# A change to a kernel

A Trainium2 kernel in raw Bass. Each change is traced through the code before it is run; then its result is given, and at the end why.

## The inputs

From the reference program:

~~~python
D_MODEL = 1024
BATCH = 1
SEQ = 512
DEPTH = 1
DEC_BATCH = 1
DEC_SEQ = 32
PAST_LEN = 512
CHUNK = 64
Q_BLOCK = 128
EPS = 1e-6
NEG = -1e30
H_A = 8
DK_A = 64
DV_A = 2 * DK_A
H_B = 8
DK_B = 64
DV_B = 64
N_BUCKETS = 32
MAX_DIST = 128
N_BRANCH = 2
N_KEYS = 128
N_EXPERTS = N_KEYS * N_KEYS
PEER_HEADS = 8
PEER_TOPK = 16
D_QUERY = 256
PEER_BLOCK = 256
QA_W = H_A * 2 * DK_A
KA_W = H_A * 2 * DK_A
VA_W = H_A * DV_A
QB_W = H_B * DK_B
KB_W = H_B * DK_B
VB_W = H_B * DV_B
F_W = H_B
G_W = N_BRANCH * D_MODEL
PROJ_WIDTH = QA_W + KA_W + VA_W + QB_W + KB_W + VB_W + F_W + G_W
kernel_name = "diff_fox_peer_streaming_encoder_step"
_drawn_inputs = setup_inputs
def setup_inputs(seed: int = 0) -> dict:
    key = jax.random.key(seed)
    ks = jax.random.split(key, 26)
    f32 = jnp.float32
    def nrm(k, shape, scale):
        return jax.random.normal(k, shape, f32) * scale
    return {
        "x_prompt": nrm(ks[0], (BATCH, SEQ, D_MODEL), 1.0),
        "x_sample": nrm(ks[1], (DEC_BATCH, DEC_SEQ, D_MODEL), 1.0),
        "cache_a_k": nrm(ks[2], (DEPTH, DEC_BATCH, PAST_LEN, H_A, 2, DK_A), 1.0),
        "cache_a_v": nrm(ks[3], (DEPTH, DEC_BATCH, PAST_LEN, H_A, DV_A), 1.0),
        "cache_b_k": nrm(ks[4], (DEPTH, DEC_BATCH, PAST_LEN, H_B, DK_B), 1.0),
        "cache_b_v": nrm(ks[5], (DEPTH, DEC_BATCH, PAST_LEN, H_B, DV_B), 1.0),
        "cache_b_logf": jax.nn.log_sigmoid(3.0 + nrm(ks[6], (DEPTH, DEC_BATCH, PAST_LEN, H_B), 0.5)),
        "rel_bias": nrm(ks[7], (N_BUCKETS, H_A), 0.5),
        "w_in": nrm(ks[8], (DEPTH, D_MODEL, PROJ_WIDTH), D_MODEL ** -0.5),
        "b_f": 3.0 + nrm(ks[9], (DEPTH, H_B), 0.5),
        "lam_q1": nrm(ks[10], (DEPTH, DK_A), 0.1),
        "lam_k1": nrm(ks[11], (DEPTH, DK_A), 0.1),
        "lam_q2": nrm(ks[12], (DEPTH, DK_A), 0.1),
        "lam_k2": nrm(ks[13], (DEPTH, DK_A), 0.1),
        "subln_g": 1.0 + nrm(ks[14], (DEPTH, DV_A), 0.05),
        "w_pa": nrm(ks[15], (DEPTH, VA_W, D_MODEL), VA_W ** -0.5),
        "w_pb": nrm(ks[16], (DEPTH, VB_W, D_MODEL), VB_W ** -0.5),
        "w_o": nrm(ks[17], (DEPTH, D_MODEL, D_MODEL), D_MODEL ** -0.5),
        "norm1_g": 1.0 + nrm(ks[18], (DEPTH, D_MODEL), 0.05),
        "norm2_g": 1.0 + nrm(ks[19], (DEPTH, D_MODEL), 0.05),
        "peer_wq": nrm(ks[20], (DEPTH, D_MODEL, PEER_HEADS * D_QUERY), D_MODEL ** -0.5),
        "peer_subkeys": nrm(ks[21], (DEPTH, PEER_HEADS, 2, N_KEYS, D_QUERY // 2), (D_QUERY // 2) ** -0.5),
        "peer_u": nrm(ks[22], (DEPTH, N_EXPERTS, D_MODEL), D_MODEL ** -0.5),
        "peer_v": nrm(ks[23], (DEPTH, N_EXPERTS, D_MODEL), PEER_HEADS ** -0.5),
        "final_g": 1.0 + nrm(ks[24], (D_MODEL,), 0.05),
    }
def setup_inputs(seed=0):
    import zlib
    import numpy as np
    out = dict(_drawn_inputs(seed))
    spreads = {}
    factors = {'cache_b_logf': 4.621, 'lam_q1': 6.36}
    for name, (base, spread) in spreads.items():
        noise = np.random.default_rng([zlib.crc32(name.encode()), seed]).standard_normal(out[name].shape)
        drawn = base * np.exp(spread * noise) if base else spread * noise
        out[name] = __import__('jax').numpy.asarray(drawn.astype(out[name].dtype))
    for name, factor in factors.items():
        out[name] = (out[name] * factor).astype(out[name].dtype)
    return out
~~~

## The kernel

This version passes the check below. Parts that the changes do not touch are left out, as marked.

~~~python
import math
from contextlib import ExitStack
import concourse.bass as bass
import numpy as np
from concourse import mybir
F32 = mybir.dt.float32
I32 = mybir.dt.int32
U32 = mybir.dt.uint32
ALU = mybir.AluOpType
ACT = mybir.ActivationFunctionType
AX = mybir.AxisListType
P = 128
D = 1024
KT = D // P
SEQ = 512
DEC = 32
PAST = 512
NTOK = SEQ + DEC
TILES = 5
HEADS = 8
# ... lines 21 to 29 left out
TOPK = 16
WIDE_ROWS = 4
PAIRS = WIDE_ROWS * TOPK + (TOPK - WIDE_ROWS) * WIDE_ROWS
SLOTS = HEADS * TOPK
# ... lines 34 to 36 left out
WBUFS = 3
RING = 8
BLOCK = 4
HALF = BLOCK // 2
DIAGS = 9
STAGES = 3
# ... lines 43 to 48 left out
TOPS = [(t, half) for t in range(TILES) for half in range(2 if t in SPLIT or t == JOINT else 1)]
# ... lines 50 to 70 left out
ZSTAGES = 4
# ... lines 72 to 74 left out
def rows_of(t):
    return P if t < TILES - 1 else DEC
# ... lines 77 to 90 left out
PACKS = 4
S_NORM, S_TURN = 1 + PACKS + 1, 2 + PACKS + 1
# ... lines 93 to 97 left out
def weight_items(event):
    what, i, p = event
    if what == "project":
# ... lines 101 to 110 left out
def weight_of(event):
    what, i, p = event
    if what == "project":
# ... lines 114 to 118 left out
    if i == JOINT or what == "sample":
# ... lines 120 to 147 left out
def make_plan():
    plan = [("norm_h", 0, 0), ("turn_h", 0, 0), ("lambdas", 0, 0)]
    for i in range(HEADS):
        plan += [("project", 0, GROUP_ITEMS[i]), ("toeplitz", i, 0)]
    behind = {0: [("bias", 0, 0)], 1: [("norm_h", 1, 0), ("load_x", 2, 0)], 6: [("turn_h", 1, 0), ("mask", 0, 0)]}
    for n, i in enumerate(GROUP_ITEMS[HEADS:]):
        plan += [("project", 0, i)] + behind.get(n, [])
    gates, queries, keys = ([("project", g, i) for i in items]
# ... lines 156 to 167 left out
    for t in range(JOINT):
        ahead = [("project", 1, i) for i in KEY_ITEMS[EARLY:]] if t == 0 else []
        if t == 1:
            ahead = [("project", KEPT_Q, i) for i in QUERY_ITEMS] + [("project", KEPT, i) for i in GATE_ITEMS]
        ahead += [("front", t + 1, p) for p in range(YPROJ)]
        if t + 1 == JOINT:
            ahead += [("sample", TILES - 1, p) for p in range(S_TURN + 1)]
        ahead += [("front", t + 1, p) for p in range(YPROJ, PIECES)]
        late = OPENING if t else 0
        parts = [[]] * late + spread(ahead, weight_of, SLOTS // HALF - FINISHED - late)
        if t == 0:
            plan.append(parts[0].pop(0))
        for b in range(SLOTS // HALF):
            plan.append(("experts", t, b))
            if t == 1 and b == 0:
                plan.append(("load_h", KEPT, 0))
            if t and b == CLOSED:
                plan.append(("finish", t - 1, 0))
            plan += parts[b] if b < len(parts) else []
            if t in SPLIT and b in LATE_AT[t]:
                plan.append(("late_top", t, LATE_AT[t].index(b)))
    for b in range(SLOTS // HALF):
        plan.append(("experts", JOINT, b))
        if b == CLOSED:
            plan.append(("finish", JOINT - 1, 0))
        if 2 <= b < 2 + 2 * 11 and b % 2 == 0:
            plan.append(("late_top", JOINT, b // 2 - 1))
        if 26 <= b < 26 + 3 * 11 and b % 3 == 2:
            plan.append(("sample_top", TILES - 1, (b - 26) // 3))
        if b == 6:
            plan.append(("pack", TILES - 1, 0))
    for b in range(SLOTS // 4 // HALF):
        plan.append(("experts", TILES - 1, b))
        if b == CLOSED:
            plan.append(("finish", JOINT, 0))
    return plan + [("finish", TILES - 1, 0)]
def cols_of_group(g):
    return sum(rows_of(t) for t in (GROUPS[g] if g < len(GROUPS) else GATE_GROUPS[g] if g in GATE_GROUPS else QUERY_GROUPS[g]))
def units_of(g, i):
    kind = PROJ[i][0]
    if kind == "f":
        return [(0,)]
    if kind in ("va", "vb"):
        return [GROUPS[g][j:j + 2] for j in range(0, len(GROUPS[g]), 2)]
    return [(0, 1)] if g in (0, 4) else [(0,), (1,)]
PLAN = make_plan()
UNITS, SAVES, SAVED_BY = {}, {}, []
_n = 0
for _what, _g, _i in PLAN:
    if _what == "project":
        UNITS[_g, _i], SAVES[_g, _i] = _n, len(SAVED_BY)
        _n += len(units_of(_g, _i))
        SAVED_BY += [_g] * len(units_of(_g, _i)) if PROJ[_i][0] in ("qa", "qb", "g") else []
        UNITS[_g, CHUNKS], SAVES[_g, CHUNKS] = _n, len(SAVED_BY)
WEIGHTS = [item for event in PLAN for item in weight_items(event)]
def landed_counts():
    count, out = [0] * WBUFS, []
    for n, _ in enumerate(WEIGHTS):
        count[n % WBUFS] += 16
        out.append(count[n % WBUFS])
    return out
LANDED = landed_counts()
def beside():
    out, stage, at = {}, "attend", None
    last = max(n for n, event in enumerate(PLAN) if event[0] == "front")
    for n, (what, i, p) in enumerate(PLAN):
        if what == "experts":
            at = (i, p)
            out[at] = "opening" if i and p < OPENING else stage if n < last else "nothing"
# ... lines 237 to 243 stand in the diff
                stage = "turn"
            out[at] = stage
# ... lines 246 to 257 stand in the diff
ADDERS = adder_counts()
def maker_counts():
    counts, out, stage = {"scalar": 0, "vector": 0}, [], beside()
    for s, (adder, n) in enumerate(ADDERS):
        who = "scalar" if stage[s // SLOTS, s % SLOTS // HALF] == "route" else "vector"
        counts[who] += adder == "tensor"
        out.append((who, counts[who]))
    return out
MAKERS = maker_counts()
def v_adds(who, s):
    return max([count for name, count in ADDERS[:s] if name == who], default=0)
def bucket_table():
    half, exact = N_BUCKETS // 2, N_BUCKETS // 4
    rel = np.arange(REL) - 255
    n = np.abs(rel)
    nf = np.maximum(n, 1).astype(np.float32)
    large = exact + (np.log(nf / np.float32(exact)) / np.float32(math.log(MAX_DIST / exact))
                     * np.float32(half - exact)).astype(np.int32)
    bucket = np.where(rel > 0, half, 0) + np.where(n < exact, n, np.minimum(large, half - 1))
    hot = (np.arange(N_BUCKETS)[:, None] == bucket[None, :]).astype(np.float32)
    hot[half - 1] -= 1.0
    return hot
def decay_table():
    t = np.zeros((16, 12), np.float32)
    t[0:8, 0], t[8:16, 1] = -1.0, 1.0
    t[8:16, 2], t[0:8, 3] = 1.0, 1.0
    for r in range(16):
        t[r, 4 + 4 * (r % 2) + r % 8 // 2] = 1.0
    return t
class Pairs:
    def __init__(self, M):
        self.flat = M.rearrange("p (h n) -> p h n", n=PAIRS)
        self.wide = self.flat[:, :, 0:WIDE_ROWS * TOPK].rearrange("p h (a b) -> p h a b", b=TOPK)
        self.narrow = self.flat[:, :, WIDE_ROWS * TOPK:PAIRS].rearrange("p h (a b) -> p h a b", b=WIDE_ROWS)
class FrontArea:
    def __init__(self, M):
        self.oa = M[:, 0:1024]
        self.ob = M[:, 1024:1536]
        self.oaT = M[:, 1536:2560].rearrange("p (k q) -> p k q", k=8)
        self.obT = M[:, 2560:3072].rearrange("p (k q) -> p k q", k=4)
        self.prob = M[:, 1536:3712].rearrange("p (b n) -> p b n", b=4)
        self.aT = M[:, 3712:4736].rearrange("p (b n) -> p b n", b=2)
        self.gates = M[:, 3072:5120]
        self.sq = M[:, 3072:4096]
        self.mT = M[:, 0:1024].rearrange("p (k q) -> p k q", k=8)
        self.ybg = M[:, 1024:1152]
        self.xbT = M[:, 1536:2560].rearrange("p (k q) -> p k q", k=8)
        self.pqT = M[:, 3072:5120].rearrange("p (k q) -> p k q", k=16)
        self.sc = M[:, 0:2048].rearrange("p (k q) -> p k q", k=PC)
        self.cand = Pairs(M[:, 3072:3072 + HEADS * PAIRS])
        self.onehot = M[:, 0:2048].rearrange("p (s a) -> p s a", a=TOPK)
        self.top1 = M[:, 2048:2304].rearrange("p (k s) -> p k s", k=PC)
        self.ix1 = M[:, 2304:2560].bitcast(U32).rearrange("p (k s) -> p k s", k=PC)
        self.ixf = M[:, 2560:2816].rearrange("p (k s) -> p k s", k=PC)
        self.top2 = M[:, 2816:2944].rearrange("p (h s) -> p h s", h=HEADS)
        self.pos2 = M[:, 2944:3072].bitcast(U32)
        self.posf, self.pc = M[:, 2304:2432], M[:, 2816:2944]
        self.pa_u = self.posf.bitcast(U32)
        self.pab = M[:, 2432:2560]
        self.e12 = M[:, 2048:2304].rearrange("p (b s) -> p b s", b=2)
        self.gsh, self.gex = self.cand.flat[:, :, 0:TOPK], self.cand.flat[:, :, TOPK:2 * TOPK]
class HalfTop:
# ... lines 320 to 387 left out
def build(nc, d):
    with ExitStack() as ctx:
# ... lines 390 to 395 left out
        ring_all = sb("ring", [P, RING * 2 * D])
        ring = ring_all[:, :].rearrange("p (r n) -> p r n", r=RING)
# ... lines 398 to 400 left out
        va = sb("va", [P, TILES, HEADS * DVA])
        vb = sb("vb", [P, TILES, HEADS * DVB])
# ... lines 403 to 407 left out
        ident = sb("ident", [P, P])
# ... lines 409 to 419 left out
        vsum = sb("vsum", [P, D])
# ... lines 421 to 423 left out
        idx = sb("idx", [P, 2, SLOTS], I32)
        stage = sb("stage", [P, STAGES, BLOCK], I32)
        gw = sb("gw", [P, 2, SLOTS])
        dots = sb("dots", [P, RING])
        gel = sb("gel", [P, RING])
        gelw = sb("gelw", [P, RING])
        diag = sb("diag", [P, DIAGS, P])
# ... lines 431 to 435 left out
        sstat = sb("sstat", [P, 16])
# ... lines 437 to 444 left out
        ones_g, cscan_g = (vsum[0:16, i * most:(i + 1) * most] for i in range(2))
# ... lines 446 to 460 left out
        xs = va[xs_rows, TILES - 1, :]
        xbs = qT[xs_rows, 0:D]
        tops = {(JOINT, half): JointTop(F, half) for half in range(2)}
        tops[TILES - 1, 0] = SampleTop(F, qT[:, D:D + 4 * P])
# ... lines 465 to 476 left out
        acc = psum("acc", 1024)
        w_landed = [sem(f"w_landed{i}") for i in range(WBUFS)]
        w_used = sem("w_used")
        x_landed = [sem(f"x_landed{t}") for t in range(TILES)]
# ... lines 481 to 490 left out
        ssq_sum = sem("ssq_sum")
# ... lines 492 to 549 left out
        row_landed = [sem(f"row_landed{r}") for r in range(RING)]
        seeded = sem("seeded")
        dotted = sem("dotted")
        gelued = sem("gelued")
        coef_set = sem("coef_set")
        gel_weighed = sem("gel_weighed")
        diag_scaled = sem("diag_scaled")
        v_added = sem("v_added")
        v_added_dve = sem("v_added_dve")
        coefd_set = sem("coefd_set")
        adders = {"tensor": v_added, "vector": v_added_dve}
        acc_read = sem("acc_read")
        y_ready = sem("y_ready")
        summed = sem("summed")
# ... lines 564 to 567 left out
        zt_all = [nc.dram_tensor(f"zt{t}", (P, 28, rows_of(t)), F32, kind="Internal").ap() for t in (0, TILES - 1)]
        zt_mid = nc.dram_tensor("zt_mid", (TILES - 2, P, 28, P), F32, kind="Internal").ap()
        h_kept = nc.dram_tensor("h_kept", (P, KT, n2), F32, kind="Internal").ap()
        zt_joint = nc.dram_tensor("zt_joint", (P, 16, WIDE), F32, kind="Internal").ap()
        zt = [zt_all[0]] + [zt_mid[t] for t in range(TILES - 2)] + [zt_all[1]]
# ... lines 573 to 615 left out
        def slots_of(t):
            return SLOTS if t < 4 else SLOTS // 4
        @block.sync
        def _(sp):
# ... lines 620 to 639 left out
            def load_cache():
# ... lines 641 to 644 left out
                load_q(sp, TILES - 1)
# ... lines 646 to 648 left out
            ahead_of_kept = PLAN[:PLAN.index(("project", KEPT_Q, QUERY_ITEMS[0]))]
# ... lines 650 to 653 left out
            for n, (kind, piece) in enumerate(WEIGHTS):
# ... lines 655 to 660 left out
                if n == WBUFS:
                    sp.dma_start(va[64:96, TILES - 1, :], d["norm2_g"].broadcast_to([32, D])).then_inc(rows_landed, 16)
                    sp.dma_start(va[96:128, TILES - 1, :], d["final_g"].rearrange("(o n) -> o n", o=1).broadcast_to([32, D])
# ... lines 664 to 675 left out
        def _(pool):
            nc.gpsimd.memset(ident[:, :], 0.0).then_inc(zeroed, 1)
# ... lines 678 to 686 left out
            nc.gpsimd.affine_select(out=ident[:, :], in_=ident[:, :], compare_op=ALU.not_equal, fill=1.0,
# ... lines 688 to 695 left out
            def gather(k, a, slot, waits):
                for who, value in waits:
                    pool.wait_ge(who, value)
                if waits:
                    pool.sem_inc(slot_free, 1)
                pool.indirect_dma_start(
                    out=ring[:, slot, :], out_offset=None, in_=d["uv"],
                    in_offset=bass.IndirectOffsetOnAxis(ap=stage[:, a, k:k + 1], axis=0),
                ).then_inc(row_landed[slot], 16)
            def experts(t, b, h):
                s0 = SLOTS * t + BLOCK * b
                q = s0 // BLOCK
                a = q % STAGES
                if b == SLOTS // BLOCK // 2 and h == 0 and (t, 1) in TOPS:
# ... lines 710 to 714 left out
                if h == 0:
                    if q >= STAGES:
                        pool.wait_ge(dotted, s0 - BLOCK * (STAGES - 1))
                    nc.gpsimd.tensor_copy(stage[:, a, :], idx[:, t % 2, BLOCK * b:BLOCK * b + BLOCK]
                                          ).then_inc(staged[a], 1)
                    pool.wait_ge(staged[a], q // STAGES + 1)
                for k in range(HALF * h, HALF * h + HALF):
                    s = s0 + k
                    waits = []
                    if s >= RING:
                        who, count = ADDERS[s - RING]
                        waits = [(dotted, s - RING + 1), (adders[who], count)]
                    gather(k, a, s % RING, waits)
# ... lines 728 to 731 left out
        def _(act):
            steps = [0]
            def step(ins):
                steps[0] += 1
                ins.then_inc(act_step, 1)
                act.wait_ge(act_step, steps[0])
# ... lines 738 to 742 left out
            def rms_root_(rows, a, b):
                norms[0] += 1
                act.wait_ge(ssq_mean, norms[0])
                nc.scalar.activation(sstat[rows, a:b], sst[rows, a:b], ACT.Sqrt).then_inc(rms_root, 1)
# ... lines 747 to 784 left out
            def keep_h(_, __):
                act.wait_ge(h_stored, 8 * TILES)
# ... lines 787 to 790 left out
            def project(g, i):
# ... lines 792 to 799 left out
                for m, unit in enumerate(units_of(g, i)):
# ... lines 801 to 818 left out
                    else:
# ... lines 820 to 824 left out
                        else:
                            b, turn = (SAVES[g, i] + m) % ZSTAGES, (SAVES[g, i] + m) // ZSTAGES
                            if turn:
# ... lines 828 to 834 left out
                    if kind in z_first:
# ... lines 836 to 844 left out
                        else:
                            act.dma_start(zt_mid[1:3, :, k0, :].rearrange("t p q -> p t q"),
                                          dst[:, 0, 0:2 * P].rearrange("p (t q) -> p t q", q=P)).then_inc(z_saved[b], 16)
                            act.dma_start(zt[TILES - 1][:, k0, :], dst[:, 0, 2 * P:n]).then_inc(z_saved[b], 16)
# ... lines 849 to 855 left out
            def attend(t, s):
# ... lines 857 to 871 left out
            def sample(p):
                t = TILES - 1
# ... lines 874 to 893 left out
                elif p == S_NORM:
# ... lines 895 to 913 left out
            def front(t, p):
# ... lines 915 to 920 left out
                elif ATTEND <= p < NORM_O:
                    attend(t, p - ATTEND)
# ... lines 923 to 948 left out
                        nc.scalar.activation(fa(t).xbT[:, 4 * half:4 * half + 4, 0:nq],
                                             bank[:, 0:4 * nq].rearrange("p (k q) -> p k q", k=4), ACT.Copy
                                             ).then_inc(xbT_stored, 1)
                    if t == JOINT:
                        act.wait_ge(xb_turned, 2 * t + 3)
                        nc.scalar.activation(fa(t).xbT[:, :, P:WIDE], banks(t)[0][:, 0:KT * DEC].rearrange("p (k q) -> p k q", k=KT),
                                             ACT.Copy).then_inc(xbT_stored, 1)
                elif QPROJ <= p < SCORE:
                    for f in (2 * (p - QPROJ), 2 * (p - QPROJ) + 1):
                        act.wait_ge(pq_mm, PC * t + f + 1)
                        nc.scalar.activation(fa(t).pqT[:, f, 0:cols_of(t)], banks(t)[f % 4][:, 0:cols_of(t)], ACT.Copy
                                             ).then_inc(pq_stored, 1)
                elif p == SCORE:
                    for q in range(4):
                        act.wait_ge(sc_mm, 4 * t + q + 1)
                        part = tops[t, q // 2].sc[0:nq, 4 * (q % 2):4 * (q % 2) + 4, :] if (t, 1) in TOPS else fa(t).sc[0:nq, 4 * q:4 * q + 4, :]
                        nc.scalar.activation(part,
                                             banks(t)[q][0:nq, 0:512].rearrange("p (k q) -> p k q", k=4), ACT.Copy
                                             ).then_inc(sc_stored, 1)
                    if t == JOINT:
                        act.wait_ge(sc_mm, 4 * t + 5)
                        nc.scalar.activation(tops[TILES - 1, 0].sc, pt[:, 0:512].rearrange("p (k q) -> p k q", k=4), ACT.Copy
                                             ).then_inc(sc_stored, 1)
                elif p == PIECES - 1:
                    act.wait_ge(g_shift, turn_of(t) + 1)
                    nc.scalar.activation(tops[t, 0].gex, tops[t, 0].gsh, ACT.Exp).then_inc(g_exp, 1)
            def pack_sample():
                t = TILES - 1
                act.wait_ge(xb_ready, t + 1)
                act.wait_ge(y_saved, 16 * (t - 1))
                for q in range(4):
                    act.dma_start(xb[DEC * q:DEC * q + DEC, t % 2, :], xbs).then_inc(packed, 16)
            def late_top(t, i):
                if i == 10:
                    act.wait_ge(g_shift, turn_of(t, 1) + 1)
                    nc.scalar.activation(tops[t, 1].gex, tops[t, 1].gsh, ACT.Exp).then_inc(g_exp, 1)
            def sample_top(i):
                if i == 10:
                    a = tops[TILES - 1, 0]
                    act.wait_ge(g_shift, turn_of(TILES - 1) + 1)
                    nc.scalar.activation(a.gex, a.gsh, ACT.Exp).then_inc(g_exp, 1)
            def gelu(slot, count):
                act.wait_ge(dotted, count)
                nc.scalar.activation(gel[:, slot:slot + 1], dots[:, slot:slot + 1], ACT.Gelu).then_inc(gelued, 1)
            def make_diag(t, s):
                slot, j, n = s % RING, s % SLOTS, ADDERS[s][1]
                made = MAKERS[s][1]
                act.wait_ge(gelued, s + 1)
                nc.scalar.activation(gelw[:, slot:slot + 1], gel[:, slot:slot + 1], ACT.Copy,
                                     scale=gw[:, t % 2, j:j + 1]).then_inc(gel_weighed, 1)
                if n > DIAGS:
                    act.wait_ge(v_added, n - DIAGS)
                act.wait_ge(gel_weighed, made)
                nc.scalar.activation(diag[:, (n - 1) % DIAGS, :], ident[:, :], ACT.Copy,
                                     scale=gelw[:, slot:slot + 1]).then_inc(diag_scaled, 1)
            def experts(t, b, h):
                s0 = SLOTS * t + BLOCK * b + HALF * h
                for s in range(s0, s0 + HALF):
                    gelu(s % RING, s + 1)
                for s in range(s0, s0 + HALF):
                    if ADDERS[s][0] == "tensor" and MAKERS[s][0] == "scalar":
# ... lines 1010 to 1015 stand in the diff
                rms_root_(slice(0, nq), 8, 9)
                act.wait_ge(y_ready, t + 1)
                out = d["o_y"][P * t:P * t + nq, :]
                act.dma_start(out, xb[0:nq, t % 2, :]).then_inc(y_saved, 16)
            load_x(0, 0)
            load_x(1, 0)
            act_stages = {"toeplitz": toeplitz, "bias": load_bias, "lambdas": lambdas, "load_x": load_x, "norm_h": norm_h, "turn_h": turn_h, "project": project, "front": front, "keep_h": keep_h, "load_h": load_h, "late_top": late_top}
            for what, t, p in PLAN:
                if what == "experts":
                    experts(t, p // 2, p % 2)
                elif what in act_stages:
                    act_stages[what](t, p)
                elif what == "sample":
                    sample(p)
                elif what == "sample_top":
                    sample_top(p)
                elif what == "pack":
                    pack_sample()
                elif what == "finish":
                    finish(t)
            act.wait_ge(kv_saved, 16 * 6)
            act.wait_ge(logf_saved, 16 * len(GROUPS))
            act.wait_ge(y_saved, 16 * TILES)
        @block.tensor
        def _(pe):
            item = [0]
            def next_w():
                n = item[0]
                pe.wait_ge(w_landed[n % WBUFS], LANDED[n])
                item[0] += 1
                return wbuf[:, n % WBUFS]
            pe.wait_ge(consts, 9)
            def spread_row(nq, row):
                for c, bank in enumerate((pt, po)):
                    last = nc.tensor.matmul(bank[0:nq, 0:512], spread_g[64:128, row, 0:nq],
                                            va[64:128, TILES - 1, c * 512:(c + 1) * 512], start=True, stop=True)
                return last
            def toeplitz(h, _):
                if h == 0:
                    pe.wait_ge(rb_spread, 1)
                    pe.wait_ge(h_stored, 8)
                if h >= 2:
                    pe.wait_ge(toep_copied, h - 1)
                nc.tensor.matmul((pt if h % 2 == 0 else po)[:, 0:REL], rbb[:, h, :], hot, start=True, stop=True
                                 ).then_inc(toep_mm, 1)
            def turn_h(t, _):
                r = rows_of(t)
                pe.wait_ge(x_normed, t + 1)
                if t:
                    pe.wait_ge(toep_copied, HEADS)
                    pe.wait_ge(h_stored, 8 * t)
                if t > 1:
                    pe.wait_ge(oT_stored, 3)
                for half, bank in enumerate((pt, po)):
                    for k in range(4):
                        f = 4 * half + k
                        last = nc.tensor.transpose(bank[:, k * r:(k + 1) * r], xin[0:r, t % 2, f * P:(f + 1) * P],
                                                   ident[0:r, 0:r])
                    last.then_inc(h_turned, 1)
            def project(g, i):
                n = cols_of_group(g)
# ... lines 1077 to 1113 left out
                pe.sem_inc(w_used, 1)
            def attend(t, step_):
# ... lines 1116 to 1144 left out
                def add_bias(n):
                    s = score_bank(t, n)
                    h = n // 2
                    if n < 16:
                        if t == 0:
                            last = nc.tensor.matmul(s[0:nq, 0:P], ident[0:nq, 0:nq], bias[0:nq, h, P:2 * P],
                                                    start=False, stop=True)
                        else:
                            last = nc.tensor.matmul(s[0:nq, nk - 2 * P:nk], ident[0:nq, 0:nq], bias[0:nq, h, :],
                                                    start=False, stop=True)
                    else:
                        last = nc.tensor.matmul(s[0:nq, nk - nq:nk], ident[:, 0:nq], causal[:, 0:nq],
# ... lines 1157 to 1159 left out
                def turn(u):
# ... lines 1161 to 1168 left out
                    for j in tiles:
                        last = nc.tensor.transpose(pt[:, j * nq:(j + 1) * nq], p[0:nq, j * P:(j + 1) * P],
                                                   ident[0:nq, 0:nq])
# ... lines 1172 to 1192 left out
                if before:
                    turn(before[0])
                if todo:
                    biases(todo)
                if len(before) > 1:
                    turn(before[1])
                for i in range(len(before)):
                    pv(before[i], i == 1)
            def sample(p):
                t = TILES - 1
                q = q_of(t)
                eye = ident[0:DEC, 0:DEC]
# ... lines 1205 to 1223 left out
                def biases(step_):
                    at = [(i, slice(DEC * i, DEC * i + DEC)) for i in range(4)]
                    if step_ < 2:
                        for m in range(2):
                            s = sample_bank(m)
                            for i, rows in at:
                                h = 4 * step_ + i
                                nc.tensor.matmul(s[rows, PAST - P:PAST], eye, bias[0:DEC, h, 0:P], start=False, stop=True)
                            for i, rows in at:
# ... lines 1233 to 1238 left out
                    for i, rows in at:
                        for m, s, r in halves:
                            nc.tensor.matmul(s[rows, 0:PAST], foxq[r, i, 0:DEC], ckey[r, 0:PAST], start=False, stop=True)
                    for i, rows in at:
# ... lines 1243 to 1245 left out
                    for m, s, r in halves:
                        for i, rows in at:
                            b = slice(32 * m, 32 * m + DEC)
                            last = nc.tensor.matmul(s[rows, PAST:NTOK], ident[b, b], causal[b, b], start=False, stop=True)
                        last.then_inc(scored, 1)
                def turn(u):
# ... lines 1252 to 1261 left out
                    for j in range(4):
                        nc.tensor.transpose(pt[:, j * P:(j + 1) * P], src[:, j * P:(j + 1) * P], ident[:, :])
                    nc.tensor.transpose(sample_tail(u)[0:DEC, 3 * P:4 * P], src[:, PAST:NTOK], ident[:, :]).then_inc(turned, 1)
# ... lines 1265 to 1282 left out
                elif p in (2, 3):
                    scores(p - 1)
                    turn(p - 2)
                    biases(p - 1)
                    pv(p - 2)
                elif p in (4, 5):
                    turn(p - 2)
                    pv(p - 2)
                elif p == S_TURN:
                    pe.wait_ge(oa_normed, t + 1)
                    for j, src in enumerate((joint.oaS[:, 0:P], joint.oaS[:, P:2 * P], joint.obS[:, :])):
                        last = nc.tensor.transpose(pt[:, j * P:(j + 1) * P], src, ident[:, :])
                    last.then_inc(o_turned, 1)
            def turn_o(t, j):
                nq = rows_of(t)
                dst = po if j == 1 else pt
                for k in range(4):
                    src = fa(t).ob[0:nq, k * P:(k + 1) * P] if j == 0 else fa(t).oa[0:nq, (4 * j - 4 + k) * P:(4 * j - 3 + k) * P]
                    last = nc.tensor.transpose(dst[:, k * nq:(k + 1) * nq], src, ident[0:nq, 0:nq])
                last.then_inc(o_turned, 1)
            def front(t, p):
                nq = rows_of(t)
                if ATTEND <= p < NORM_O:
                    attend(t, p - ATTEND)
# ... lines 1307 to 1314 left out
                elif YPROJ <= p < OPROJ:
# ... lines 1316 to 1329 left out
                    pe.sem_inc(w_used, 1)
# ... lines 1331 to 1338 left out
                    pe.sem_inc(w_used, 1)
                elif OPROJ <= p < NORM_X:
# ... lines 1341 to 1351 left out
                    last.then_inc(o_mm, 1)
                    pe.wait_ge(o_mm, 4 * t + c + 1)
                    pe.sem_inc(w_used, 1)
                elif p == NORM_X:
                    if t == 0:
                        pe.wait_ge(h_stored, 8 * TILES)
                    pe.wait_ge(rows_landed, 32)
                    spread_row(nq, 0).then_inc(g2_spread, 1)
                elif p == TURN_X:
                    pe.wait_ge(xb_ready, t + (2 if t == JOINT else 1))
                    for half, bank in enumerate((pt, po)):
                        for k in range(4):
                            f = 4 * half + k
                            last = nc.tensor.transpose(bank[:, k * nq:(k + 1) * nq],
                                                       xb[0:nq, t % 2, f * P:(f + 1) * P], ident[0:nq, 0:nq])
                        last.then_inc(xb_turned, 1)
                    if t == JOINT:
                        for f in range(KT):
                            last = nc.tensor.transpose(banks(t)[0][:, f * DEC:(f + 1) * DEC], xbs[:, f * P:(f + 1) * P],
                                                       ident[xs_rows, xs_rows])
                        last.then_inc(xb_turned, 1)
                elif QPROJ <= p < SCORE:
                    if p == QPROJ:
                        pe.wait_ge(xbT_stored, 2 * t + (3 if t == JOINT else 2))
                    c = p - QPROJ
                    w = next_w()
                    for j in range(2):
                        f = 2 * c + j
                        if f >= 4:
                            pe.wait_ge(pq_stored, PC * t + f - 3)
                        for k in range(8):
                            last = nc.tensor.matmul(banks(t)[f % 4][:, 0:cols_of(t)], w[:, k, j * P:(j + 1) * P],
                                                    fa(t).xbT[:, k, 0:cols_of(t)], start=(k == 0), stop=(k == 7))
                        last.then_inc(pq_mm, 1)
                    pe.wait_ge(pq_mm, PC * t + 2 * c + 2)
                    pe.sem_inc(w_used, 1)
                elif p == SCORE:
                    subkT = next_w().rearrange("p a (b k) -> p (a b) k", b=2)
                    pe.wait_ge(pq_stored, PC * t + PC)
                    for q in range(4):
                        for k in range(4):
                            last = nc.tensor.matmul(banks(t)[q][0:nq, k * P:(k + 1) * P], fa(t).pqT[:, 4 * q + k, 0:nq],
                                                    subkT[:, 4 * q + k, :], start=True, stop=True)
                        last.then_inc(sc_mm, 1)
                    if t == JOINT:
                        for q in range(4):
                            for k in range(4):
                                last = nc.tensor.matmul(pt[DEC * q:DEC * q + DEC, k * P:(k + 1) * P],
                                                        fa(t).pqT[:, 4 * q + k, P:WIDE], subkT[:, 4 * q + k, :],
                                                        start=True, stop=True)
                        last.then_inc(sc_mm, 1)
                    pe.wait_ge(sc_mm, 4 * t + (5 if t == JOINT else 4))
                    pe.sem_inc(w_used, 1)
            def seed(t):
                nq = rows_of(t)
                if t:
                    pe.wait_ge(acc_read, t)
                else:
                    pe.wait_ge(sc_stored, 4)
                rows, row = (xs_rows, xs) if t > JOINT else (slice(0, P), x2[:, :])
                for c in range(2):
                    last = nc.tensor.matmul(acc[0:nq, c * 512:(c + 1) * 512], ident[rows, rows],
# ... lines 1414 to 1448 stand in the diff
            for what, t, p in PLAN:
                if what in ("experts", "finish") and held and not (what == "finish" and t < TILES - 1):
                    experts(*held)
                    held = None
                if what == "experts":
                    if t == 0 and p == 0:
                        seed(0)
                    held = (t, p // 2, p % 2)
                elif what == "finish" and t < TILES - 1:
                    seed(t + 1)
                elif what == "sample":
                    if p == S_TURN and held:
                        experts(*held)
                        held = None
                    sample(p)
                elif what in pe_stages:
                    if what == "front" and p in (NORM_O, TURN_O, TURN_X) and held:
                        experts(*held)
                        held = None
                    pe_stages[what](t, p)
        @block.vector
        def _(dve):
            steps = [0]
            def step(ins):
                steps[0] += 1
                ins.then_inc(dve_step, 1)
                dve.wait_ge(dve_step, steps[0])
            norms = [0]
            sums = [0]
            def rms_mean(rows, a, b, width, from_act=True):
                if from_act:
                    sums[0] += 1
                    dve.wait_ge(ssq_sum, sums[0])
                nc.vector.tensor_scalar(sst[rows, a:b], sst[rows, a:b], 1.0 / width, EPS, ALU.mult, ALU.add
                                        ).then_inc(ssq_mean, 1)
            def rms_invert(rows, a, b):
                norms[0] += 1
                dve.wait_ge(rms_root, norms[0])
                r, t = sstat[rows, a:b], newton[rows, 0:b - a]
                step(nc.vector.reciprocal(r, r))
                step(nc.vector.tensor_tensor(t, r, r, ALU.mult))
                step(nc.vector.tensor_tensor(t, t, sst[rows, a:b], ALU.mult))
                step(nc.vector.tensor_scalar(t, t, -0.5, 1.5, ALU.mult, ALU.add))
                step(nc.vector.tensor_tensor(r, r, t, ALU.mult))
            neglam = lams[:, 5:6]
            def lambdas(_, __):
                dve.wait_ge(hot_landed, 32)
                nc.vector.tensor_copy(rbb, rb.rearrange("p (h o) -> p h o", o=1).broadcast_to([N_BUCKETS, HEADS, P])
                                      ).then_inc(rb_spread, 1)
                dve.wait_ge(small_landed, 16 * 8)
                for j in range(2):
                    a = lamw[:, 2 * j * DKA:(2 * j + 1) * DKA]
                    nc.vector.tensor_tensor_reduce(out=a, in0=a, in1=lamw[:, (2 * j + 1) * DKA:(2 * j + 2) * DKA],
                                                   scale=1.0, scalar=0.0, op0=ALU.mult, op1=ALU.add,
                                                   accum_out=lams[:, j:j + 1]).then_inc(lam_dot, 1)
                dve.wait_ge(lam_exp, 1)
                step(nc.vector.tensor_tensor(lams[:, 4:5], lams[:, 3:4], lams[:, 2:3], ALU.subtract))
                step(nc.vector.tensor_scalar(lams[:, 5:6], lams[:, 4:5], -LAMBDA_INIT, None, ALU.add))
                step(nc.vector.tensor_scalar(colsub[:, :], colsub[:, :], 1.0 - LAMBDA_INIT, None, ALU.mult))
            def mask_bias(_, __):
                dve.wait_ge(bias_landed, 16 * HEADS)
                nc.vector.memset(bias[0:CHUNK, :, 2 * P - CHUNK:2 * P], NEG).then_inc(bias_ready, 1)
# ... lines 1511 to 1518 left out
            def turn_h(t, _):
                r = rows_of(t)
                rms_invert(slice(0, r), t, t + 1)
                nc.vector.tensor_scalar(xin[0:r, t % 2, :], xin[0:r, t % 2, :], sstat[0:r, t:t + 1], None, ALU.mult
                                        ).then_inc(x_normed, 1)
            def project(g, i):
# ... lines 1525 to 1541 left out
            def open_attention(t):
                nq = rows_of(t)
                if t == TILES - 1:
# ... lines 1545 to 1557 left out
            def attend(t, s, waiting):
# ... lines 1559 to 1589 left out
            def sample(p):
                t = TILES - 1
# ... lines 1592 to 1621 left out
                elif p == S_NORM:
# ... lines 1623 to 1626 left out
                elif p == S_TURN:
                    rms_invert(slice(0, P), 0, 2)
                    oa_h = joint.oaS.rearrange("p (h e) -> p h e", h=2)
                    nc.vector.tensor_tensor(oa_h, oa_h, sstat[:, 0:2].rearrange("p (h o) -> p h o", o=1)
# ... lines 1631 to 1654 left out
            def max8(vals, src, count, half):
                for j in range(count):
                    last = nc.vector.max(vals(j)[:, 8 * half:8 * half + 8], src(j))
                step(last)
            def index8(vals, index, src, count, half):
                for j in range(count):
# ... lines 1661 to 1663 left out
            def strike8(vals, src, count):
                for j in range(count):
                    last = nc.vector.match_replace(src(j), vals(j)[:, 0:8], src(j), -3.0e38)
                step(last)
            def top(t, i, half=0):
                par = t % 2
                a, turn = tops[t, half], turn_of(t, half)
# ... lines 1671 to 1727 left out
                else:
# ... lines 1729 to 1732 left out
                    dve.wait_ge(g_exp, turn + 1)
                    gexp, part = a.gex, slice(sums_at, sums_at + heads)
                    step(nc.vector.tensor_reduce(sst[:, part], gexp, AX.X, ALU.add))
                    step(nc.vector.reciprocal(sstat[:, part], sst[:, part]))
                    nc.vector.tensor_tensor(gw[:, par, here].rearrange("p (h s) -> p h s", h=heads), gexp,
                                            sstat[:, part].rearrange("p (h o) -> p h o", o=1)
                                            .broadcast_to([P, heads, TOPK]), ALU.mult).then_inc(route_ready, 1)
            def front(t, p, waiting=None):
                nq = rows_of(t)
                if ATTEND <= p < NORM_O:
                    attend(t, p - ATTEND, waiting)
# ... lines 1744 to 1749 left out
                elif p == TURN_O:
                    rms_invert(slice(0, nq), 0, 8)
                    oa_h = fa(t).oa[0:nq, :].rearrange("p (h e) -> p h e", h=HEADS)
                    nc.vector.tensor_tensor(oa_h, oa_h, sstat[0:nq, 0:8].rearrange("p (h o) -> p h o", o=1)
# ... lines 1754 to 1764 left out
                elif p == TURN_X:
# ... lines 1766 to 1770 left out
                    for c, bank in enumerate((pt, po)):
                        cc = slice(c * 512, (c + 1) * 512)
                        last = nc.vector.scalar_tensor_tensor(xb[0:nq, t % 2, cc], x2[0:nq, cc], sstat[0:nq, 0:1],
                                                              bank[0:nq, 0:512], ALU.mult, ALU.mult)
                    last.then_inc(xb_ready, 1)
                    if t == JOINT:
                        for c, bank in enumerate((pt, po)):
                            cc = slice(c * 512, (c + 1) * 512)
                            last = nc.vector.scalar_tensor_tensor(xbs[:, cc], xs[:, cc], sstat[xs_rows, 1:2],
# ... lines 1780 to 1783 left out
            def dot(t, slot, landed):
                dve.wait_ge(row_landed[slot], landed)
                u = ring[:, slot, 0:D]
                nc.vector.tensor_tensor_reduce(out=u, in0=u, in1=xb[:, t % 2, :], scale=1.0, scalar=0.0,
                                               op0=ALU.mult, op1=ALU.add, accum_out=dots[:, slot:slot + 1]
                                               ).then_inc(dotted, 1)
            def weigh(t, slot, parity, g, gelus, adds):
                nq = rows_of(t)
                if adds is not None:
                    dve.wait_ge(v_added, adds)
                dve.wait_ge(gelued, gelus)
                pick = ident if t < TILES - 1 else sel32
                nc.vector.tensor_scalar(diag[:, parity, 0:nq], pick[:, 0:nq], gel[:, slot:slot + 1], g,
                                        ALU.mult, ALU.mult).then_inc(coef_set, 1)
            def add_v(t, slot, turn, g, gelus, coefs, adds):
                dve.wait_ge(gelued, gelus)
                c = coefd[:, turn:turn + 1]
                nc.vector.tensor_scalar(c, gel[:, slot:slot + 1], g, None, ALU.mult).then_inc(coefd_set, 1)
                dve.wait_ge(coefd_set, coefs)
                v = ring[:, slot, D:2 * D]
                if adds is None:
                    if t:
                        dve.wait_ge(summed, t)
                    last = nc.vector.tensor_scalar(vsum[:, :], v, c, None, ALU.mult)
                else:
                    dve.wait_ge(v_added_dve, adds)
                    last = nc.vector.scalar_tensor_tensor(vsum[:, :], v, c, vsum[:, :], ALU.mult, ALU.add)
                last.then_inc(v_added_dve, 1)
            def dots_of(t, b, h):
                for k in range(HALF * h, HALF * h + HALF):
                    s = SLOTS * t + BLOCK * b + k
                    dot(t, s % RING, 16 * (s // RING + 1))
            def weights(t, b, h):
                for k in range(HALF * h, HALF * h + HALF):
                    s = SLOTS * t + BLOCK * b + k
                    who, n = ADDERS[s]
                    weight = gw[:, t % 2, BLOCK * b + k:BLOCK * b + k + 1]
                    if who == "tensor" and MAKERS[s][0] == "vector":
                        weigh(t, s % RING, (n - 1) % DIAGS, weight, s + 1, n - DIAGS if n > DIAGS else None)
                    elif who == "vector":
                        add_v(t, s % RING, n % STAGES, weight, s + 1, n, None if n == v_adds("vector", SLOTS * t) + 1 else n - 1)
            def experts(t, b, h):
                if b == SLOTS // BLOCK // 2 and h == 0 and (t, 1) in TOPS:
                    dve.wait_ge(route_ready, turn_of(t, 1) + 1)
                if b == 0 and h == 0:
                    dve.wait_ge(route_ready, turn_of(t) + 1)
                    if t == TILES - 1:
                        dve.wait_ge(packed, 16 * 4)
                dots_of(t, b, h)
            def finish(t):
# ... lines 1834 to 1836 left out
                dve.wait_ge(summed, t + 1)
                nc.vector.tensor_scalar(xb[0:nq, t % 2, :], acc[0:nq, :], sstat[0:nq, 8:9], None, ALU.mult
# ... lines 1839 to 1845 left out
            dve_stages = {"lambdas": lambdas, "mask": mask_bias, "norm_h": norm_h, "turn_h": turn_h, "project": project}
            waiting = None
            for n, (what, t, p) in enumerate(PLAN):
# ... lines 1849 to 1858 left out
                elif what == "sample":
                    sample(p)
# ... lines 1861 to 1911 left out
~~~

## The check

Each version is built for the chip and then run in the instruction-level simulator with its race detector on. The run must end, and the outputs must be finite and agree with the reference within bounds. A version can fail by a data race, a semaphore race, a deadlock, NaN or inf, wrong values, a read of memory that it has not written, or a refusal by the build. The simulator fills memory that was never written with NaN and refuses most reads of bytes that still belong to an earlier tile.

## Change 1, to the kernel above

~~~diff
--- before.py
+++ after.py
@@ -237,7 +237,7 @@
         elif at and what == "project":
             out[at] = stage = "project"
         elif at and what == "sample":
-            out[at] = stage = "turn" if p >= S_NORM else "sample"
+            out[at] = stage = "turn" if p >= S_NORM else "attend"
         elif at and what == "front":
             stage = "attend" if p < NORM_O else "route" if p >= TOP else "project"
             if p in (NORM_O, TURN_O, NORM_X, TURN_X):
@@ -246,12 +246,13 @@
             if p == PIECES - 1:
                 stage = "nothing"
     return out
-ON_VECTOR = {"sample": (0, 1, 3, 4, 6), "project": (0, 1, 2, 3, 4, 5, 6, 7), "attend": (1, 3, 6), "route": (), "turn": (), "nothing": (1, 4, 6),
+ON_VECTOR = {"project": (0, 1, 2, 3, 4, 5, 6, 7), "attend": (1, 3, 6), "route": (), "turn": (), "nothing": (1, 4, 6),
              "opening": (0, 1, 2, 3, 4, 5, 6, 7)}
+ROWS = SLOTS * (TILES - 1) + SLOTS // 4
 def adder_counts():
     counts, out, stage = {"tensor": 0, "vector": 0}, [], beside()
-    for s in range(SLOTS * (TILES - 1) + SLOTS // 4):
-        who = "vector" if s % 8 in ON_VECTOR[stage[s // SLOTS, s % SLOTS // HALF]] else "tensor"
+    for s in range(ROWS):
+        who = "vector" if s % 8 in ON_VECTOR[stage[s // SLOTS, s % SLOTS // HALF]] and s < ROWS - HALF else "tensor"
         counts[who] += 1
         out.append((who, counts[who]))
     return out
@@ -1010,6 +1011,8 @@
                         make_diag(t, s)
             def finish(t):
                 nq = rows_of(t)
+                if t == TILES - 1:
+                    step(nc.scalar.activation(sstat[0:nq, 15:16], ident[0:nq, 0:1], ACT.Sqrt))
                 act.wait_ge(summed, t + 1)
                 act.wait_ge(dotted, SLOTS * t + slots_of(t))
                 rms_sum(xb[0:nq, t % 2, :], acc[0:nq, :], slice(0, nq), 8)
@@ -1414,35 +1417,42 @@
                                             row[:, c * 512:(c + 1) * 512], start=True, stop=False,
                                             skip_group_check=True)
                 last.then_inc(seeded, 1)
-            def add_v(t, slot, parity, maker, count):
+            def add_v(t, slot, parity, maker, count, ends=False):
                 nq = rows_of(t)
                 pe.wait_ge(diag_scaled if maker == "scalar" else coef_set, count)
                 for c in range(2):
                     last = nc.tensor.matmul(acc[0:nq, c * 512:(c + 1) * 512], diag[:, parity, 0:nq],
                                             ring[:, slot, D + c * 512:D + (c + 1) * 512],
-                                            start=False, stop=False, skip_group_check=True)
+                                            start=False, stop=ends, skip_group_check=True)
                 last.then_inc(v_added, 1)
+                if ends:
+                    pe.wait_ge(v_added, count)
+                    pe.sem_inc(summed, 1)
             def close(t):
                 nq = rows_of(t)
                 pick = ident if t < TILES - 1 else sel32
                 pe.wait_ge(v_added_dve, v_adds("vector", SLOTS * t + slots_of(t)))
                 for c in range(2):
                     last = nc.tensor.matmul(acc[0:nq, c * 512:(c + 1) * 512], pick[:, 0:nq],
-                                            vsum[:, c * 512:(c + 1) * 512], start=False, stop=True,
+                                            vsum[:, c * 512:(c + 1) * 512], start=False, stop=t < TILES - 1,
                                             skip_group_check=True)
-                last.then_inc(summed, 1)
+                if t < TILES - 1:
+                    last.then_inc(summed, 1)
                 coming = min(t + 1, JOINT)
                 pe.wait_ge(xbT_stored, 2 * coming + 2)
                 if coming == JOINT:
                     pe.wait_ge(sc_stored, 4 * JOINT + 5)
                 spread_row(nq, 1).then_inc(gf_spread, 1)
             def experts(t, b, h):
+                ends = b == slots_of(t) // BLOCK - 1 and h
+                if ends and t == TILES - 1:
+                    close(t)
                 for k in range(HALF * h, HALF * h + HALF):
                     s = SLOTS * t + BLOCK * b + k
                     who, n = ADDERS[s]
                     if who == "tensor":
-                        add_v(t, s % RING, (n - 1) % DIAGS, *MAKERS[s])
-                if b == slots_of(t) // BLOCK - 1 and h:
+                        add_v(t, s % RING, (n - 1) % DIAGS, *MAKERS[s], ends=s == ROWS - 1)
+                if ends and t < TILES - 1:
                     close(t)
             pe_stages = {"toeplitz": toeplitz, "turn_h": turn_h, "project": project, "front": front}
             held = None
~~~

### Trace

1. Hunks in order.
   - `beside()`: `sample` pieces before S_NORM now give stage "attend". This feeds ADDERS and MAKERS.
   - `ON_VECTOR` loses its "sample" key. `ROWS` is new, and the last HALF rows are forced to "tensor".
   - ACT `finish`: for the last tile, a Sqrt of `ident[0:nq, 0:1]` into `sstat[0:nq, 15:16]`, through `step`.
   - PE `add_v`: new `ends` argument. With it, `stop=True`, then a wait on `v_added` and a bare increment of `summed`.
   - PE `close`: for the last tile, no stop and no increment of `summed`.
   - PE `experts`: for the last tile, `close` runs before the last half block, and `ends=s == ROWS - 1` marks row 543.

2. Stage table. With SLOTS = 8*16 = 128, HALF = 2 and TILES = 5, ROWS = 512 + 32 = 544. "attend" exists in `ON_VECTOR` with residues (1, 3, 6). Does any printed path still produce "sample"? The initial value and every printed assignment give attend, project, turn, route, nothing or opening. The lookup closes. The split moves residues 0 and 4 from DVE to PE. Both `make_diag` and `weights` derive from the same ADDERS and MAKERS, and `gather` waits on `ADDERS[s - RING]`, so producers and consumers move together.

3. Last rows. `s < ROWS - HALF` makes 542 and 543 tensor rows. Their diag slot is `(n - 1) % DIAGS`, guarded by `v_added >= n - DIAGS`, on DVE in `weigh`. The last vector row is therefore at most 541.

4. Early `close`. Its half block is b = 32//4 - 1 = 7, h = 1, covering rows 542 and 543. It waits `v_added_dve` for `v_adds("vector", 544)`, a count that stops at row 541 or earlier. Can this deadlock? Such a row needs its gather, whose ring slot is released by row 533 or earlier. It also needs its gelu, which needs only its dot. None of these needs rows 542 or 543 on PE. The `xbT_stored` and `sc_stored` waits name JOINT = 3, a front that ended long before. No cycle appears in the printed lines.

5. `held`. At `("finish", 4, 0)` the test `not (what == "finish" and t < TILES - 1)` holds, so the last half block is issued there. For t < 4, `ends and t < TILES - 1` calls `close` after the adds, as before.

6. Accumulation order. The accumulator now receives the vsum product and then rows 542 and 543, all with `start=False`, so the additions keep the sum. By the Trainium skill's PSUM page, the last-matmul flag has no observable effect on the chip. The `spread_row` matmuls go to `pt` and `po`, not to `acc`, so they do not clear its bits.

7. ACT Sqrt. ScalarE reads ident, an SBUF tensor written at the start, in which the column holds 1 and 0, and the roots are finite. Does DVE use `sstat` column 15? `top` may write there, since `sums_at` is among the left-out lines. However, `route_ready` is incremented by the instruction that reads that slice, and DVE waits on `route_ready` before dots that ACT awaits as `dotted` 544. Column 8, used by the finish root, is a different one. `step` counts its own semaphore. This closes.

8. The new end signal. The call is `add_v(t, s % RING, (n - 1) % DIAGS, *MAKERS[s], ends=s == ROWS - 1)`, so `count` is `MAKERS[s][1]`. Inside:
   `last.then_inc(v_added, 1)`
   `pe.wait_ge(v_added, count)`
   `pe.sem_inc(summed, 1)`.
   Does `count` equal the number of `v_added` increments up to and including row 543? `v_added` rises once for every tensor row, whichever engine made its diagonal. Its total is n = `ADDERS[543][1]`. `maker_counts` keeps two counts, `counts[who] += adder == "tensor"`, one for scalar-made rows and one for vector-made rows. So n = V + S at row 543, and `count` is only one of the two.

9. Which one, and is the other zero? Row 543 is in stage (4, 15), which comes after the last front event, so its stage is "nothing", or "opening" if that limit reached it. Neither is "route", so the maker is "vector" and `count` = V. For S: a front piece with p >= TOP sets "route" and writes `out[at] = stage`. Piece PIECES - 1 is the last entry of `ahead` for t = 0, 1 and 2, since JOINT = 3. `at` is set by then, because an experts event precedes the pieces. Nothing after it in that part rewrites that entry, for `late_top` has no branch in `beside`. Each of these three half blocks therefore ends as "route". `ON_VECTOR["route"]` is empty, so both its rows are tensor rows with maker "scalar". Hence S >= 3*2 = 6.

10. By hand: the wait asks for V = n - S <= n - 6. When PE issues row 543's matmuls, the add numbered n - 6 or earlier suffices. The wait can pass with row 543's matmuls, and several before it, still in flight. Does queue order rescue it? The PSUM page of the Trainium skill says a sequencer-only increment waits for prior matmuls to be dispatched, not completed, so it is no completion signal. `pe.sem_inc(summed, 1)` is exactly that kind of increment. The old form attached the increment to the closing matmul.

11. Consumers. ACT runs `act.wait_ge(summed, t + 1)`, that is 5, then `dotted` 544, then `rms_sum(xb..., acc[0:nq, :], ...)`. `dotted` 544 comes before the gelu of row 543 and orders nothing about the matmul. ACT's preload Sqrt does not order PE either. So ScalarE may read both banks of `acc` on partitions 0 to 31 while TensorE writes them. DVE's later `tensor_scalar` from `acc` also waits on `summed` 5, though lines before it are left out. Nothing printed orders row 543's write before ACT's read. The same skill page counts such an overlap in one bank and quadrant as a collision.

12. Could it surface first as a semaphore fault? `summed` has PE increments only. The fifth follows `seed(4)`, which waits `acc_read` 4, so the fourth is already seen. `v_added` rises from PE matmuls alone. No ambiguity is found there.

13. Weighing. Stage table, early close, flags and Sqrt all hold. The end signal waits for the vector-maker count where the total tensor-add count is needed, short by at least 6. The missing order exists on every schedule, so a race detector should report the `acc` write of the last adds against ScalarE's read. Wrong values would be only a consequence. The forecast is a data race on PSUM at the last finish.

Verdict before the run: it fails with a data race (chance of passing: 5 in 100).

### Result

The version failed with a data race.

~~~text
PsumBankConflict: PSUM bank conflict (core 0): Activation READ(acc) and the earlier PE WRITE(acc) both use PSUM bank 6, partitions 0-31, and nothing orders them: the earlier instruction is PE instruction #3716 and engine Activation is only synchronized with PE instructions through #3701.
Prior Instruction I-11919 :  PE Matmult wait:S[coef_set]>=200 out=[dt.float32@acc_set:[[1024, 32], [1, 512]]] in=[dt.float32@ring_set+15360:[[16384, 128], [1, 512]], dt.float32@diag_set+768:[[1152, 128], [1, 32]]] start_tensor_calc=False stop_tensor_calc=True tile_size=(128, 32) tile_position=(0, 0) 
Current Instruction I-6891 : ACT Activation wait:S[dotted]>=544 out=[dt.float32@xb_set:[[2048, 32], [1, 1024]], dt.float32@sst_set+8:[[16, 32], [1, 1]]] in=[dt.float32@acc_set:[[1024, 32], [1, 1024]], 0, 1, 0] func=ActivationFunctionType.Square  update:S[ssq_sum]++1
~~~

## Trying a fix

Steps 8 to 11 found this: PE #3716, with stop_tensor_calc=True, is row 543's matmul. Its coef_set>=200 is the count wrongly reused for v_added, which does not order Activation's Square after #3716; the report has it synchronized only through #3701. The wait must use ADDERS[ROWS - 1][1]; no other printed wait mixes these counts.

~~~diff
--- before.py
+++ after.py
@@ -1427,5 +1427,5 @@
                 last.then_inc(v_added, 1)
                 if ends:
-                    pe.wait_ge(v_added, count)
+                    pe.wait_ge(v_added, ADDERS[ROWS - 1][1])
                     pe.sem_inc(summed, 1)
             def close(t):
~~~

v_added rises once per tensor row, so its total at row 543 is exactly ADDERS[ROWS - 1][1]. PE can then increment summed only after the closing matmul completes, which orders the reads of acc on ScalarE and VectorE. The count is reachable, since that matmul's increment is issued before the wait. What remains is a second fault hidden behind this one, perhaps in the left-out finish lines; that is unlikely. Chance of passing: 92 in 100.

The patched version passed the check.

The pass confirms that the total count orders the reads of `acc` in the simulator; the patched version was not run on a chip. The patch cures the fault: the bare increment of `summed` now follows the completion of row 543's add. Early `close` and the Sqrt stay, and no overlap that was safe is given up. Passing `n` from `experts` into `add_v` would serve as well. The pass does not prove each hunk alone.

## Why change 1 failed

The deciding rule is from the PSUM page of the Trainium skill: a sequencer-only increment is no completion signal for matmuls before it, so a wait or an explicit drain in front of it has to cover them all. Before change 1, `close` issued the last matmul into `acc` and carried `last.then_inc(summed, 1)` on it, so no count was needed. By the same page, a chip would be exposed to error 1004 and wrong reads.

The trace in hindsight. Steps 8 to 10 decided it and hold. The result settles the vector-maker count at 200. `diag_set+768` gives diagonal slot 6, so (n - 1) % 9 = 6 and n cannot equal 200, because 199 % 9 = 1; this confirms that scalar-made rows exist, as step 9 argued. That step took `PIECES - 1 >= TOP` and the behaviour of `spread` from lines left out. Step 4 left unprinted parts open, and the pass of the patched version, which keeps early `close`, removes the doubt of a deadlock in the simulator. Step 7 rested on an unseen `sums_at`; the same pass shows no race there.

To carry over. When a completion signal becomes a wait followed by a bare increment, check that the waited value counts every increment of that same semaphore up to and including the one of the last write to be signalled, not a per-producer subtotal such as the one in `MAKERS`, or attach the increment to the last matmul itself.
